# A change to a kernel

A Trainium2 kernel in raw Bass. Each change is traced through the code before it is run; then its result is given, and at the end why.

## The inputs

From the reference program:

~~~python
D_MODEL = 2048
BATCH = 1
SEQ = 256
DEPTH = 1
POOL_WINDOWS = (2, 4, 8, 16)
POOL_GROUPS = 4
POOL_GROUP_DIM = D_MODEL // 16
POOL_WIDTH = POOL_GROUPS * POOL_GROUP_DIM
GDN_HEAD_DIM = 128
GDN_HEADS = (3 * D_MODEL // 8) // GDN_HEAD_DIM
GDN_WIDTH = GDN_HEADS * GDN_HEAD_DIM
GDN_CONV = 4
GDN_CHUNK = 64
LRU_BLOCK_DIM = 128
LRU_WIDTH = D_MODEL - POOL_WIDTH - GDN_WIDTH
LRU_BLOCKS = LRU_WIDTH // LRU_BLOCK_DIM
LRU_CONV = 4
LRU_C = 8.0
IN_SIZES = (POOL_WIDTH, GDN_WIDTH, GDN_WIDTH, GDN_WIDTH, GDN_WIDTH, GDN_HEADS, GDN_HEADS, LRU_WIDTH, LRU_WIDTH)
IN_COLS = POOL_WIDTH + 4 * GDN_WIDTH + 2 * GDN_HEADS + 2 * LRU_WIDTH
D_FF = 3 * D_MODEL
FFN_CONV = 3
EPS = 1e-6
DEPTH_2 = 2
CHUNK = 64
Q_BLOCK = 128
N_BRANCH = 3
BRANCH_WIDTH = D_MODEL // 2
A_NOPE = 128
A_ROPE = 64
A_V = 128
A_HEADS = BRANCH_WIDTH // A_V
A_Q_RANK = D_MODEL // 4
A_KV_RANK = D_MODEL // 8
A_ROPE_THETA = 10000.0
B_DK = 64
B_DV = 128
B_HEADS = BRANCH_WIDTH // B_DV
B_ROT = B_DK // 4
def setup_inputs(seed=0):
    out = dict(first_inputs(seed))
    for name, value in second_inputs(seed + 1).items():
        if name != "x":
            out[name + "_2"] = value
    return out
def setup_inputs(seed=0):
    import zlib
    import numpy as np
    out = dict(_drawn_inputs(seed))
    spreads = {}
    factors = {'norm1_w': 3.225,
     'pool_b': 8.0,
     'gdn_norm_w': 5.776,
     'lru_conv_b': 2.809,
     'lru_ba': 8.0,
     'lru_bx': 8.0,
     'norm2_w': 3.378,
     'g_pre_2': 4.1,
     'a_g_cq_2': 8.0,
     'a_g_ckv_2': 8.0,
     'a_g_q_2': 8.0,
     'a_g_k_2': 8.0,
     'b_g_q_2': 8.0,
     'b_g_k_2': 8.0,
     'b_g_sub_2': 8.0,
     'c_g_q_2': 8.0,
     'c_g_k_2': 8.0,
     'c_rel_bias_2': 4.687}
    for name, (base, spread) in spreads.items():
        noise = np.random.default_rng([zlib.crc32(name.encode()), seed]).standard_normal(out[name].shape)
        drawn = base * np.exp(spread * noise) if base else spread * noise
        out[name] = jnp.asarray(drawn.astype(out[name].dtype))
    for name, factor in factors.items():
        out[name] = (out[name] * factor).astype(out[name].dtype)
    return out
~~~

## The kernel

This version passes the check below. Parts that the changes do not touch are left out, as marked.

~~~python
from contextlib import ExitStack
import concourse.bass as bass
import numpy as np
from concourse import mybir
F32 = mybir.dt.float32
F32R = mybir.dt.float32r
ALU = mybir.AluOpType
ACT = mybir.ActivationFunctionType
LN_EXP = "natural_log_exp_and_others"
GELU_TANH = "gelu_apprx_tanh_and_others"
SIGMOID = "sigmoid_and_others"
P = 128
# ... lines 13 to 80 left out
def build_program(nc, t, out):
    with ExitStack() as ctx:
# ... lines 83 to 105 left out
        bank = [ctx.enter_context(nc.psum_tensor(f"bank{i}", [P, 512], F32)) for i in range(2)]
# ... lines 107 to 282 left out
        pd, py = sig, pre
# ... lines 284 to 1303 left out
def hybrid_layers(nc, t, out, ctx, S, g):
# ... lines 1305 to 1308 left out
    bank, m, sqx, tn, rn, mid = (g[k] for k in ("bank", "m", "sqx", "tn", "rn", "mixed"))
# ... lines 1310 to 1313 left out
    with ExitStack() as scope:
# ... lines 1315 to 1375 left out
        def walk(eng, l, pair_body, head_body, comb_body, latents, pair_hooks, pair_tail, head_hooks, head_tail, table):
# ... lines 1377 to 1379 left out
            def later_pair(i):
                def hooks(k):
                    pair_tail(l, i - 2, k)
                    pair_hooks(l, i - 1, k)
                return hooks
# ... lines 1385 to 1391 left out
            def later_head(br, two, e):
                def hooks(k):
                    head_hooks(l, br, two - 1 + e, 1 - e, k)
                    head_tail(l, br, two - 1, e, k)
                return hooks
            def last_head(br, i):
                def hooks(k):
                    if k % 2 == 0:
                        step = 2 * (i % 2) + k // 2
                        if i < 2:
                            later_head(br, pairs, 0)(step)
                        else:
                            head_tail(l, br, pairs - 1, 1, step)
                return hooks
# ... lines 1406 to 1543 left out
        def _(act):
# ... lines 1545 to 1593 left out
            def out_hi(T, slot):
                act.wait_ge(S["o_gated"], T + 1)
                act.activation(mid[:, slot, 0:SEQ], oy[:, :].unsqueeze(1), ACT.Copy).then_inc(S["hi_out"], 1)
            def pair_hooks(l, j, k):
                T, pair = head_no(l, BR_A, 2 * j), l * (NH // 2) + j
                if k == ("mid", 0):
# ... lines 1600 to 1643 left out
            def pair_body(l, i, hooks):
                n, pair = base(l) + L_A + i, l * (NH // 2) + i
                T = head_no(l, BR_A, 2 * i)
                for b in range(4):
                    cols = {1: UQ, 2: HALF}.get(b, UNIT)
                    hooks(("front", b))
# ... lines 1650 to 1652 left out
                    hooks(("mid", b))
                    split_hi_part(act, n + (b + 1) // 4, (b + 1) % 4, 1, cols)
                    hooks(b)
# ... lines 1656 to 1681 left out
            def head_body(l, br, two, e, hooks):
                i = 2 * two + e
                n, T = base(l) + (L_B, L_C)[br - 1] + i, head_no(l, br, i)
                for b in range(4):
                    hooks(("front", b))
                    split_hi_part(act, n + (b + 1) // 4, (b + 1) % 4, 0)
                    hooks(("mid", b))
                    split_hi_part(act, n + (b + 1) // 4, (b + 1) % 4, 1)
                    hooks(b)
# ... lines 1691 to 1707 left out
            def comb_body(l, br, i, hooks, split_y=False):
                n = base(l) + L_COMB[br] + i
                for b in range(4):
                    split_hi(act, n + (b + 1) // 4, (b + 1) % 4, (HALF, UNIT)[b % 2])
                    hooks(b)
# ... lines 1713 to 1720 left out
                if split_y:
                    act.wait_ge(S["y_done"], l * 2 * KT + KT + 2 * i + 2)
                    act.activation(mid[:, bass.ds(2 * i + 8, 2), 0:SEQ], y[:, bass.ds(2 * i, 2), :], ACT.Copy).then_inc(S["y_hi"], 1)
            for l in range(NL):
# ... lines 1725 to 1739 left out
                def latent_hi(part):
                    at, n = LATENT[part]
                    act.wait_ge(S["lat_n"], 7 * l + at + n)
                    act.activation(mid[:, LAT + at:LAT + at + n, 0:SEQ], y[:, 8 + at:8 + at + n, :], ACT.Copy).then_inc(S["lat_hi"], 1)
# ... lines 1744 to 1772 left out
                for c in range(2):
                    act.activation(mid[:, 4 * c:4 * c + 4, 0:SEQ], y[:, 8 + 4 * c:12 + 4 * c, :], ACT.Copy).then_inc(S["y_hi"], 1)
# ... lines 1775 to 1788 left out
        def _(dve):
# ... lines 1790 to 1807 left out
            def rotate(T, B):
                dve.wait_ge(S["score1"], B)
                dve.wait_ge(S["qk_n"], 2 * T + 2)
                dve.memset(stat[:, 3, 2:3], 0.0)
                dve.stream_shuffle(rs, rope, B_PARTNERS).then_inc(S["b_rot"], 1)
                dve.wait_ge(S["b_rot"], B + 1)
                dve.tensor_tensor(rs, rs, sin_b.unsqueeze(1).broadcast_to([P, 2, SEQ]), ALU.mult).then_inc(S["b_sin"], 1)
                dve.tensor_tensor(rope, rope, cos_b.unsqueeze(1).broadcast_to([P, 2, SEQ]), ALU.mult).then_inc(S["b_cos"], 1)
                dve.wait_ge(S["b_sin"], B + 1)
                dve.wait_ge(S["b_cos"], B + 1)
                for k, r in enumerate((slice(0, 64), slice(64, P))):
                    dve.tensor_tensor(qk[r, k, :], rope[r, 0, :], rs[r, 0, :], ALU.add).then_inc(S["b_rope"], 1)
                dve.tensor_tensor(qk[:, 2, :], rope[:, 1, :], rs[:, 1, :], ALU.add).then_inc(S["b_rope"], 1)
            def maxima(br, T, B):
                dve.wait_ge(S["p_tr"], T)
                for c in range(2 if br == BR_B else 1):
                    cnt = B if c else T
                    dve.wait_ge(S[f"score{c}"], cnt + 1)
                    if br == BR_C:
                        dve.wait_ge(S["bias_ok"], B + 1)
                    msk = bias_t if br == BR_C else mask
                    dve.memset(stat[:, 3, c:c + 1], 0.0)
                    for k, (a, b) in enumerate(((0, P), (P, 3 * P))):
                        ins = dve.tensor_tensor_reduce(sc[:, c, a:b], m[3 + c][:, a:b], msk[:, a:b], 1.0, -3.0e38, ALU.add,
                                                       ALU.max, stat[:, 2, 2 * c + k:2 * c + k + 1])
                        ins.then_inc(S[f"max{c}"], 1)
                    dve.wait_ge(S[f"max{c}"], 2 * cnt + 2)
                    dve.tensor_scalar(stat[:, 0, 2 * c:2 * c + 2], stat[:, 2, 2 * c:2 * c + 2], -1.0, None, ALU.mult).then_inc(S[f"neg_max{c}"], 1)
            def divide(br, T, B):
                dve.wait_ge(S["prob0"], 2 * T + 2)
                if br == BR_B:
                    dve.wait_ge(S["prob1"], 2 * B + 2)
                nstat = 4 if br == BR_B else 2
                dve.reciprocal(stat[:, 2, 0:nstat], stat[:, 1, 0:nstat]).then_inc(S["recip"], 1)
                dve.wait_ge(S["recip"], T + 1)
                if br == BR_B:
                    dve.tensor_scalar(stat[:, 2, 2:4], stat[:, 2, 2:4], lam[:, 4:5], None, ALU.mult).then_inc(S["b_lam"], 1)
                    dve.wait_ge(S["b_lam"], B + 1)
                for k, (a, b) in enumerate(((0, P), (P, 3 * P))):
                    dve.tensor_scalar(sc[:, 0, a:b], sc[:, 0, a:b], stat[:, 2, k:k + 1], None, ALU.mult).then_inc(S["p_norm"], 1)
                if br == BR_B:
                    dve.wait_ge(S["p_norm"], 2 * T + 2)
                    for k, (a, b) in enumerate(((0, P), (P, 3 * P))):
                        dve.scalar_tensor_tensor(sc[:, 0, a:b], sc[:, 1, a:b], stat[:, 2, 2 + k:3 + k], sc[:, 0, a:b],
                                                 ALU.mult, ALU.add).then_inc(S["b_diff"], 1)
            def out_low(B):
                dve.wait_ge(S["b_hi"], B + 1)
                dve.tensor_tensor(osq_r[:, SEQ:2 * SEQ], osq, osq_r[:, 0:SEQ].bitcast(F32), ALU.subtract).then_inc(S["b_low"], 1)
            def gate_out(br, T, B, e):
                o = m[2] if br == BR_A and e == 0 else m[5]
                dve.wait_ge(S["o_mm"], T + 1)
                dve.wait_ge(S["lo_out"], T)
                dve.wait_ge(S["hi_out"], T)
                if br == BR_B:
                    dve.wait_ge(S["b_rs"], B + 1)
                    dve.scalar_tensor_tensor(oy[:, :], o[:, 0:SEQ], gq[:, 4:5], ors, ALU.mult, ALU.mult).then_inc(S["b_on"], 1)
                    dve.wait_ge(S["b_on"], B + 1)
                dve.wait_ge(S["z_silu"], T + 1)
                dve.tensor_tensor(oy[:, :], oy[:, :] if br == BR_B else o[:, 0:SEQ], zs[:, e, :], ALU.mult).then_inc(S["o_gated"], 1)
            def out_lo(T, slot):
                dve.wait_ge(S["hi_out"], T + 1)
                dve.wait_ge(S["o_gated"], T + 1)
                dve.tensor_tensor(mid[:, slot, SEQ:2 * SEQ], oy[:, :].unsqueeze(1), mid[:, slot, 0:SEQ].bitcast(F32),
                                  ALU.subtract).then_inc(S["lo_out"], 1)
            def pair_turn(pair):
                dve.wait_ge(S["qr_n"], pair + 1)
                dve.memset(stat[:, 3, 2:3], 0.0)
                dve.stream_shuffle(rope[:, 1, :], rope[:, 0, :], A_PARTNERS).then_inc(S["qr_rot"], 1)
                dve.wait_ge(S["qr_rot"], pair + 1)
                dve.tensor_tensor(rope[:, 1, :], rope[:, 1, :], sin_a, ALU.mult).then_inc(S["qr_s"], 1)
                dve.tensor_tensor(rope[:, 0, :], rope[:, 0, :], cos_a, ALU.mult).then_inc(S["qr_s"], 1)
            def pair_rope(pair):
                dve.wait_ge(S["qk_zero"], 1)
                dve.wait_ge(S["qr_s"], 2 * pair + 2)
                for k, r in enumerate((slice(0, 64), slice(64, P))):
                    dve.tensor_tensor(qk[r, k, :], rope[r, 0, :], rope[r, 1, :], ALU.add).then_inc(S["qr_rope"], 1)
            def pair_hooks(l, j, k):
                T, pair = head_no(l, BR_A, 2 * j), l * (NH // 2) + j
                if k == ("mid", 0):
                    norm(l, BR_A, T, None, 0)
# ... lines 1888 to 1899 stand in the diff
            def pair_tail(l, j, k):
                T = head_no(l, BR_A, 2 * j)
                if k == 0:
                    out_lo(T, place(BR_A, 2 * j))
                    gate_out(BR_A, T + 1, None, 1)
                elif k == 1:
                    out_lo(T + 1, place(BR_A, 2 * j + 1))
            def head_hooks(l, br, two, e, k):
                j = 2 * two + e
                T, B = head_no(l, br, j), b_no(l, j)
                if k == 0:
                    norm(l, br, T, B, 0)
                    if e == 1:
                        z_one(T - 1, 0)
                        z_one(T, 1)
                    if br == BR_B:
                        rotate(T, B)
                elif k == 2:
                    maxima(br, T, B)
                    if br == BR_B:
                        divide(br, T, B)
                elif k == 3 and br == BR_C:
                    divide(br, T, B)
            def head_tail(l, br, two, e, k):
                j = 2 * two + e
                T, B = head_no(l, br, j), b_no(l, j)
                if k == 1 and br == BR_B:
                    out_low(B)
                elif k == 2:
                    gate_out(br, T, B, e)
                elif k == 3:
                    out_lo(T, place(br, j))
            def pair_body(l, i, hooks):
                n, pair = base(l) + L_A + i, l * (NH // 2) + i
                for b in range(4):
                    hooks(("front", b))
                    if b in (1, 2):
                        at_least(dve, "z_silu", head_no(l, BR_A, 2 * i))
# ... lines 1938 to 1950 stand in the diff
                    elif b == 3:
                        dve.wait_ge(S["qr_rs"], pair + 1)
                        dve.wait_ge(S["qr_pre"], pair + 1)
                        dve.scalar_tensor_tensor(rope[:, 0, :], pre[:, 2, :], gq[:, 1:2], ors, ALU.mult, ALU.mult).then_inc(S["qr_n"], 1)
                        pair_turn(pair)
            def head_body(l, br, two, e, hooks):
                i = 2 * two + e
# ... lines 1958 to 1963 stand in the diff
                    hooks(b)
                    if b < 2:
                        first_b = br == BR_B and isinstance(i, int) and i == 0 and b == 0
                        dve.wait_ge(S["qk_n"], 2 * T - 2 if first_b else 2 * T)
                    elif e == 0:
                        continue
                    else:
                        dve.wait_ge(S["z_silu"], T - 1)
                    dve.wait_ge(S["unit_done"], 4 * n + b + 1)
                    scaled(dve, pre[:, (0, 3, 7, 8)[b], :], bank[b % 2]).then_inc(S[f"bank{b % 2}"], 2 - e)
            def comb_body(l, br, i, hooks, split_y=False):
                n = base(l) + L_COMB[br] + i
                for b in range(4):
                    split_lo(dve, n + (b + 1) // 4, (b + 1) % 4, (HALF, UNIT)[b % 2])
                    hooks(b)
                    s = b // 2
                    if b % 2 == 0:
                        dve.wait_ge(S["bank1"], 2 * (n - N_FIRST) + s - 1)
                        evict(dve, n, b, sg[:, s, :])
                        continue
                    if shares_unit(br, i):
                        dve.wait_ge(S["gate_e"], shared_gate_no(l, br, i, s) + 1)
                        dve.tensor_scalar(sg[:, s, :], sg[:, s, :], 1e18, 1.0, ALU.min, ALU.add).then_inc(S["gate_1p"], 1)
                    dve.wait_ge(S["gate_sig"], gate_no(l, br, i, s) + 1)
                    dve.wait_ge(S["unit_done"], 4 * n + b + 1)
                    j = bass.ds(2 * i + s, 1)
                    if br == BR_A:
                        dve.tensor_tensor(y[:, j, :], sg[:, s, :].unsqueeze(1), bank[1][:, 0:SEQ].unsqueeze(1), ALU.mult).then_inc(S["bank1"], 1)
                    else:
                        dve.tensor_tensor(yt[:, s, :], sg[:, s, :], bank[1][:, 0:SEQ], ALU.mult).then_inc(S["bank1"], 1)
                        dve.wait_ge(S["bank1"], 2 * (n - N_FIRST) + s + 1)
                        dve.tensor_tensor(y[:, j, :], y[:, j, :], yt[:, s, :].unsqueeze(1), ALU.add).then_inc(S["y_done"], 1)
                if split_y:
                    dve.wait_ge(S["y_done"], l * 2 * KT + KT + 2 * i + 2)
                    dve.wait_ge(S["y_hi"], 6 * l + i + 1)
                    two = bass.ds(2 * i + 8, 2)
                    dve.tensor_tensor(mid[:, two, SEQ:2 * SEQ], y[:, bass.ds(2 * i, 2), :], mid[:, two, 0:SEQ].bitcast(F32),
                                      ALU.subtract).then_inc(S["y_lo"], 1)
            for l in range(NL):
                n0 = base(l)
                def gains():
                    dve.wait_ge(S["v2_in"], 16)
                    dve.wait_ge(S["lam0_in"], 16)
                    for k, (name, scale) in enumerate((("aq_n", A_SCALE), ("aq_r", A_SCALE), ("bq", B_SCALE), ("cq_h", C_SCALE))):
                        dve.tensor_scalar(gq[:, k:k + 1], vec(l, name), scale, None, ALU.mult).then_inc(S["gq"], 1)
                    dve.tensor_scalar(gq[:, 4:5], vec(l, "bsub"), lam0[:, l, 1:2], None, ALU.mult).then_inc(S["gq"], 1)
                    lv = vec(l, "lam")
                    dve.tensor_tensor(lam[:, 0:2], lv[:, 0:4:2], lv[:, 1:4:2], ALU.mult).then_inc(S["lam_p"], 1)
                def lambdas():
                    dve.wait_ge(S["lam_e"], l + 1)
                    dve.tensor_tensor(lam[:, 4:5], lam[:, 3:4], lam[:, 2:3], ALU.subtract).then_inc(S["lam_d"], 1)
                    dve.wait_ge(S["lam_d"], 2 * l + 1)
                    dve.tensor_tensor(lam[:, 4:5], lam[:, 4:5], lam0[:, l, 0:1], ALU.subtract).then_inc(S["lam_d"], 1)
                    dve.wait_ge(S["lam_d"], 2 * l + 2)
                def latent_normed(part):
                    dve.wait_ge(S["lat_rs"], 3 * l + part + 1)
                    gains_of = (vec(l, "cq"), vec(l, "ckv"), vec(l, "ak_r"))[part]
                    at, n = LATENT[part]
                    for k in range(n):
                        dve.scalar_tensor_tensor(y[:, 8 + at + k, :], y[:, at + k, :], gains_of[:, k:k + 1], lat_rs[:, part, :],
                                                 ALU.mult, ALU.mult).then_inc(S["lat_n"], 1)
                def latent_lo(part):
                    at, n = LATENT[part]
                    two = slice(LAT + at, LAT + at + n)
                    dve.wait_ge(S["lat_hi"], 2 * l + part + 1)
                    dve.wait_ge(S["lat_n"], 7 * l + at + n)
                    dve.tensor_tensor(mid[:, two, SEQ:2 * SEQ], y[:, 8 + at:8 + at + n, :], mid[:, two, 0:SEQ].bitcast(F32),
                                      ALU.subtract).then_inc(S["lat_lo"], 1)
                for b in range(8):
                    n = n0 + b // 4
                    split_lo(dve, n0 + (b + 1) // 4, (b + 1) % 4, {5: HALF, 6: HALF}.get(b, UNIT))
                    if b == 0:
                        if l == 0:
                            final_factor()
                        dve.wait_ge(S["norm_r"], 2 * l + 9)
                    elif b == 1:
                        gains()
                    elif b == 5:
                        lambdas()
                        dve.wait_ge(S["rn_tr"], l + 1)
# ... lines 2044 to 2072 left out
                for c in range(2):
                    dve.wait_ge(S["y_hi"], 6 * l + c + 5)
                    dve.tensor_tensor(mid[:, 4 * c:4 * c + 4, SEQ:2 * SEQ], y[:, 8 + 4 * c:12 + 4 * c, :],
                                      mid[:, 4 * c:4 * c + 4, 0:SEQ].bitcast(F32), ALU.subtract).then_inc(S["y_lo"], 1)
# ... lines 2077 to 2095 left out
        def _(pe):
            def lat(first, n):
                return lambda k: (mid[:, LAT + first + k % n, 0:SEQ], mid[:, LAT + first + k % n, SEQ:2 * SEQ])
# ... lines 2099 to 2206 left out
            def pair_body(l, i, hooks):
                n, pair = base(l) + L_A + i, l * (NH // 2) + i
                for b in range(4):
                    hooks(b)
# ... lines 2211 to 2239 left out
            def head_body(l, br, two, e, hooks):
                n = base(l) + (L_B, L_C)[br - 1] + 2 * two + e
                for b in range(4):
                    hooks(b)
# ... lines 2244 to 2250 left out
            def comb_body(l, br, i, hooks, split_y=False):
                n = base(l) + L_COMB[br] + i
                for b in range(4):
                    hooks(b)
# ... lines 2255 to 2260 left out
                    unit(pe, n, b, of(mid, SLOT[br]), [(bank[1][:, 0:SEQ], 0, 8, True, True)])
            for l in range(NL):
# ... lines 2263 to 2305 left out
                def split_parts(k):
                    k = (k + 8) % KT
                    return mid[:, k, 0:SEQ], mid[:, k, SEQ:2 * SEQ]
# ... lines 2309 to 2423 left out
~~~

## The check

Each version is built for the chip and then run in the instruction-level simulator with its race detector on. The run must end, and the outputs must be finite and agree with the reference within bounds. A version can fail by a data race, a semaphore race, a deadlock, NaN or inf, wrong values, a read of memory that it has not written, or a refusal by the build. The simulator fills memory that was never written with NaN and refuses most reads of bytes that still belong to an earlier tile.

## Change 1, to the kernel above

~~~diff
--- before.py
+++ after.py
@@ -1888,12 +1888,12 @@
                     pair_rope(pair)
                 elif k == ("front", 1):
                     maxima(BR_A, T, None)
-                elif k == ("mid", 1):
+                elif k == ("ahead", 1):
                     divide(BR_A, T, None)
                     norm(l, BR_A, T + 1, None, 1)
                 elif k == ("front", 2):
                     maxima(BR_A, T + 1, None)
-                elif k == ("mid", 2):
+                elif k == ("ahead", 2):
                     divide(BR_A, T + 1, None)
                 elif k == 3:
                     gate_out(BR_A, T, None, 0)
@@ -1938,13 +1938,14 @@
                         evict(dve, n, b - 1, pre[:, 7 + b - 1, :])
                     if b < 3:
                         cols = {1: UQ, 2: HALF}.get(b, UNIT)
+                        hooks(("ahead", b))
                         split_lo_part(dve, n, b + 1, 0, cols)
                         hooks(("mid", b))
                         split_lo_part(dve, n, b + 1, 1, cols)
                         hooks(b)
                     else:
+                        hooks(b)
                         split_lo_part(dve, n + 1, 0, 0)
-                        hooks(b)
                         split_lo_part(dve, n + 1, 0, 1)
                     if b in (1, 2):
                         z_one(head_no(l, BR_A, 2 * i + b - 1), b - 1)
@@ -1958,6 +1959,7 @@
                 n, T = base(l) + (L_B, L_C)[br - 1] + i, head_no(l, br, i)
                 for b in range(4):
                     hooks(("front", b))
+                    hooks(("ahead", b))
                     split_lo_part(dve, n + (b + 1) // 4, (b + 1) % 4, 0)
                     hooks(("mid", b))
                     split_lo_part(dve, n + (b + 1) // 4, (b + 1) % 4, 1)
~~~

### Trace

1. The diff, hunk by hunk.
- Vector `pair_hooks`: `divide(BR_A, T, None)` and `norm(l, BR_A, T + 1, None, 1)` move from key `("mid", 1)` to `("ahead", 1)`. `divide(BR_A, T + 1, None)` moves from `("mid", 2)` to `("ahead", 2)`. Touched: `stat`, `sc[:, 0]`, the destinations of `norm`; `prob0`, `recip`, `p_norm`.
- Vector `pair_body`, b < 3: a call `hooks(("ahead", b))` is added before part 0 of the split of unit b+1.
- Same body, b = 3: `hooks(b)` moves ahead of part 0 of unit (n+1, 0). Touched: `gate_out`, `oy`, `m[2]`, `o_gated`.
- Vector `head_body`: a call `hooks(("ahead", b))` is added after the front call and before part 0.

2. Is the new key delivered everywhere the old one was? `later_pair` forwards any k to `pair_tail` and `pair_hooks`. In `pair_tail` a tuple matches neither 0 nor 1. Both Vector bodies that issue `("mid", b)` now issue `("ahead", b)`. `comb_body` issues only integers, so it loses no call. The wrapper that carries the last pair into the first heads may lie in the omitted lines 1385 to 1391; its filtering cannot be checked. The printed issuers and `later_pair` close on equality of k.

3. Could the tuple break a wrapper? `last_head` computes `k % 2`, which a tuple would reject. `("front", b)` already reaches every wrapper given to `head_body`, before the new call, so a tuple is already an accepted key there. In `head_hooks` and `head_tail` a tuple fails all comparisons. No duplicate increments arise.

4. Does the Vector order of the attention steps change? For a pair at b = 1 the old order is `maxima(T)`, any evict, split part 0, `divide(T)`, `norm(T+1)`, part 1. The new order is `maxima(T)`, evict, `divide(T)`, `norm(T+1)`, part 0, part 1. At b = 2 `maxima(T+1)` still precedes `divide(T+1)`. With T = 0, divide waits `prob0` >= 2, increments `recip` to 1, waits 1, and raises `p_norm` to 2. With T = 1 the values are 4, 2 and 4; for T = 7 they are 16, 8 and 16. The attention sequence on this queue is unchanged, so its counts agree.

5. Are the hoisted accesses ordered without the split's waits? `divide` reads `stat[:, 1, 0:2]` and scales `sc[:, 0]` after `dve.wait_ge(S["prob0"], 2 * T + 2)`, so both ScalarE pieces are complete. It overwrites `stat[:, 2, 0:2]`, last read by the negation in `maxima`; ScalarE's prob work needs `neg_max0`, and `prob0` follows it. The reciprocal is read after `recip`, which matters because the Trainium skill's VectorE page says DRAIN does not make a same-engine read-after-write safe. The body of `norm` is omitted. For PE's read of the old `qk`, `maxima(T)` already waited `score0` >= T + 1. Its input waits are unseen.

6. Can `divide(T)` at b = 1 deadlock? It now withholds part 0 of unit (n, 2) as well as part 1. ScalarE needs `neg_max0`, already incremented by the front call. Its printed `pair_body` does `split_hi_part` for unit b+1, where a high part must precede its low part; waiting on the same unit's low part would be circular already. PE calls `hooks(1)` before its unit-1 work and `hooks(2)` before unit 2. Unit (n, 1) was split at b = 0, both parts. Only work after the first half of unit (n, 2) could form a new cycle; a PE hook there is not printed. The same argument at b = 2 uses unit (n, 2), fully split at b = 1. The exact ScalarE prob position and slot waits are omitted.

7. Can b = 3 deadlock? `gate_out(T, 0)` waits `o_mm` >= T + 1, `lo_out` >= T, `hi_out` >= T and `z_silu` >= T + 1. Previously part 0 of (n+1, 0) preceded it. PE reaches its `hooks(3)` with unit (n, 3) still ahead, and that unit was split at b = 2. `lo_out` >= T comes from earlier `out_lo` calls on this queue. `hi_out` comes from ScalarE for the previous head. `z_silu` for T belongs to the previous pair, whose `z_one` calls ran one body earlier. No printed producer needs (n+1, 0).

8. Does moving the gate disturb `oy` or a bank? `oy` is overwritten after `hi_out` >= T; the former Vector reader is covered by `lo_out` >= T. `m[2]` is read after `o_mm`. The split's weight buffers are not operands of the gate. `out_hi` waits `o_gated` >= T + 1, an increment attached to the write. This closes on those waits.

9. Are operands or space at risk? No instruction or tile is new, only positions. `head_body` adds calls that emit just the moved pair work.

10. Weighing: no printed fault is met. The riskiest move is `divide` ahead of part 0, closed for data by `dve.wait_ge(S["prob0"], 2 * T + 2)` and for progress by the earlier unit already being split. Residual risk is a cycle through the unseen split waits, or an input of `norm` that the split's wait had ordered. The forecast is a pass.

Verdict before the run: it passes the check (chance of passing: 80 in 100).

### Result

The version passed the check. It also gave the right result on a Trainium2 chip.

## Why change 1 passed

A near version deadlocked:

~~~text
DeadlockException: Deadlock detected!
simulate(): machine quiescent with 22 timeline(s) still parked — deadlock:
  Core 0: DVE waits for an instruction of its own.
  The program has branches, so an instruction said to be still to come may never run.
  Core 0: DVE is stuck at I-12845 (EventSemaphore, just before kernel.py:173): qk_n (Sem146) is 14 and must be >= 16. DVE I-12873 (TensorScalarPtr, kernel.py:1806) would add 1, but comes 19 instructions after this wait, on the same engine; 41 more instructions would add to it.
[cut]
~~~

From that version to this one:

~~~diff
--- before.py
+++ after.py
@@ -1960,4 +1960,5 @@
                 for b in range(4):
                     hooks(("front", b))
+                    hooks(("ahead", b))
                     split_lo_part(dve, n + (b + 1) // 4, (b + 1) % 4, 0)
                     hooks(("mid", b))
~~~

The easiest break is the handover from the last pair to the first BR_B head. `later_pair` delays `pair_hooks` by one body, so the last pair's steps, likely through a wrapper in left-out lines, must be called by `head_body`. The change moves `norm(l, BR_A, T + 1, None, 1)` from `("mid", 1)` to `("ahead", 1)`. The line that keeps it alive is `hooks(("ahead", b))` in `head_body`.

The near version differs only by lacking that line. BR_A has 8 heads, and the waits count two `qk_n` increments per head. With the last head's norm never emitted, the count stays at 14. In the first BR_B head, T = 8: the `first_b` case at b = 0 asks for 2 * 8 - 2 = 14, and b = 1 asks for 2 * 8 = 16. That is the message's "is 14 and must be >= 16". The blocked wait is likely this one; the message does not name its statement. The next increment lies 19 instructions later on the same engine, so the Vector queue blocks itself.

The rule comes from code and message: a step moved to a new hook key must be called in every body that runs it, before the first wait that counts it. Here the call precedes the b = 1 wait. The `divide` and gate moves keep their own waits, such as `prob0` and `o_mm`.

The trace in hindsight. The forecast was right. Step 2 decided it: both Vector bodies that issued `("mid", b)` now issue `("ahead", b)`. It did not carry this to the handover numbers, 14 and then 16, and step 10 ranked `divide` as riskiest instead. Steps 2, 5, 6 and 7 rested partly on left-out lines: the handover wrapper, the body of `norm`, the ScalarE prob waits and the PE hooks. So did step 8's statement on the split's buffers. The simulator pass settles its doubts about a cycle or an unordered `norm` input for the checker; the separate chip run gave the right result.

To carry over. When a software-pipelined step moves to a new hook key, check that every body which runs the delayed step calls that key, the first body of the next phase included, and compare the semaphore count there with the first wait that includes the step.
